# A change to a kernel

A Trainium2 kernel in raw Bass. Each change is traced through the code before it is run; then its result is given, and at the end why.

## The inputs

From the reference program:

~~~python
D_MODEL = 1024
BATCH = 1
SEQ = 128
DEPTH = 2
DEC_BATCH = 1
DEC_SEQ = 512
PAST_LEN = 128
GRID_W = 64
H_A = 4
D_A = 64
H_B = 4
D_B = 128
CONV_K = 5
CHUNK = 64
H_C = 4
D_C = 128
WIN_R = 8
WIN_C = 16
N_EXPERTS = 16
D_EXPERT = 1024
EC_FACTOR = 2
Q_BLOCK = 128
ROPE_BASE = 10000.0
EPS = 1e-6
NEG = -1e30
W_A = H_A * 2 * D_A
W_B = H_B * D_B
W_C = H_C * D_C
SPLIT_SIZES = (W_A, W_A, W_A,
               W_B, W_B, W_B, W_B,
               2 * H_B, 2 * H_B,
               W_C, W_C, W_C,
               D_MODEL, D_MODEL, D_MODEL)
D_IN = 3 * W_A + 4 * W_B + 4 * H_B + 3 * W_C + 3 * D_MODEL
kernel_name = 'hybrid_diffusion_prefix_trunk_step'
_drawn_inputs = setup_inputs
def setup_inputs(seed: int = 0) -> dict:
    key = jax.random.key(seed)
    keys = iter(jax.random.split(key, 40))
    def nrm(shape, scale):
        return jax.random.normal(next(keys), shape, jnp.float32) * scale
    D = D_MODEL
    dt = jnp.exp(jax.random.uniform(next(keys), (DEPTH, 2, H_B), jnp.float32, math.log(1e-3), math.log(1e-1)))
    return {
        'x_prompt': nrm((BATCH, SEQ, D), 1.0),
        'x_sample': nrm((DEC_BATCH, DEC_SEQ, D), 1.0),
        'c': nrm((DEC_BATCH, D), 1.0),
        'cache_diff_k': nrm((DEC_BATCH, DEPTH, PAST_LEN, H_A, 2 * D_A), 1.0),
        'cache_diff_v': nrm((DEC_BATCH, DEPTH, PAST_LEN, H_A, 2 * D_A), 1.0),
        'cache_na_k': nrm((DEC_BATCH, DEPTH, PAST_LEN, H_C, D_C), 1.0),
        'cache_na_v': nrm((DEC_BATCH, DEPTH, PAST_LEN, H_C, D_C), 1.0),
        'state_delta': nrm((DEC_BATCH, DEPTH, 2, H_B, D_B, D_B), 0.1),
        'c_ctx': nrm((D,), 1.0),
        'w_ada': nrm((DEPTH, D, 6 * D), 0.5 * D ** -0.5),
        'b_ada': nrm((DEPTH, 6 * D), 0.02),
        'g_norm1': 1.0 + nrm((DEPTH, D), 0.02),
        'g_norm2': 1.0 + nrm((DEPTH, D), 0.02),
        'w_in': nrm((DEPTH, D, D_IN), D ** -0.5),
        'conv_w': nrm((DEPTH, CONV_K, 3 * W_B), CONV_K ** -0.5),
        'a_log': jnp.log(jax.random.uniform(next(keys), (DEPTH, 2, H_B), jnp.float32, 1.0, 16.0)),
        'dt_bias': jnp.log(jnp.expm1(dt)),
        'g_onorm': 1.0 + nrm((DEPTH, D_B), 0.02),
        'lam_qk': nrm((DEPTH, 4, D_A), 0.1),
        'g_subln': 1.0 + nrm((DEPTH, 2 * D_A), 0.02),
        'rpb': nrm((DEPTH, H_C, 2 * WIN_R - 1, 2 * WIN_C - 1), 0.1),
        'w_br_a': nrm((DEPTH, W_A, D), W_A ** -0.5),
        'w_br_b': nrm((DEPTH, W_B, D), W_B ** -0.5),
        'w_br_c': nrm((DEPTH, W_C, D), W_C ** -0.5),
        'w_out': nrm((DEPTH, D, D), D ** -0.5),
        'w_router': nrm((DEPTH, D, N_EXPERTS), D ** -0.5),
        'w_e_gate': nrm((DEPTH, N_EXPERTS, D, D_EXPERT), D ** -0.5),
        'w_e_up': nrm((DEPTH, N_EXPERTS, D, D_EXPERT), D ** -0.5),
        'w_e_down': nrm((DEPTH, N_EXPERTS, D_EXPERT, D), D_EXPERT ** -0.5),
        'g_final': 1.0 + nrm((D,), 0.02),
    }
def setup_inputs(seed=0):
    import zlib
    import numpy as np
    out = dict(_drawn_inputs(seed))
    spreads = {}
    factors = {'cache_na_k': 3.719,
     'cache_na_v': 3.182,
     'state_delta': 3.342,
     'g_norm2': 6.615,
     'g_onorm': 8.0,
     'g_subln': 8.0,
     'rpb': 64.0,
     'g_final': 8.555}
    for name, (base, spread) in spreads.items():
        noise = np.random.default_rng([zlib.crc32(name.encode()), seed]).standard_normal(out[name].shape)
        drawn = base * np.exp(spread * noise) if base else spread * noise
        out[name] = __import__('jax').numpy.asarray(drawn.astype(out[name].dtype))
    for name, factor in factors.items():
        out[name] = (out[name] * factor).astype(out[name].dtype)
    return out
~~~

## The kernel

This version passes the check below. Parts that the changes do not touch are left out, as marked.

~~~python
import math
from contextlib import ExitStack
import numpy as np
import concourse.bass as bass
from concourse import mybir
F32 = mybir.dt.float32
U32 = mybir.dt.uint32
ALU = mybir.AluOpType
ACT = mybir.ActivationFunctionType
AX = mybir.AxisListType.X
P = 128
D = 1024
KD = D // P
DEPTH = 2
TS, TP = 512, 128
T = TS + TP
NT = T // P
NTS = TS // P
H = 4
BR = H * P
NE, DE = 16, 1024
SLS = 2 * TS // NE
SLP = 2 * TP // NE
SL = SLS + SLP
NPAIR = NE // 2
SLOTP = 32
NPT = NE * SLOTP // P
GRID_W = 64
GROWS = TS // GRID_W
WIN_R, WIN_C = 8, 16
# ... lines 31 to 44 left out
for _s in [("va", 0), ("qa", 0), ("kc", 0), ("ka", 0), ("qc", 0), ("vc", 0)] + [("g" + b, i) for b in "ab" for i in (0, 1)]:
# ... lines 46 to 58 left out
for _c, (_n, _i) in enumerate(PLAN):
# ... lines 60 to 64 left out
for _e in range(NE + 1):
    if _e < NE:
        MOE += [(_e, "g0"), (_e, "g1")]
    if _e:
        MOE += [(_e - 1, "d0"), (_e - 1, "d1")]
    if _e < NE:
        MOE += [(_e, "u0"), (_e, "u1")]
MOE_AT = {_m: _q for _q, _m in enumerate(MOE)}
# ... lines 73 to 94 stand in the diff
def unit_no(l, name, i=0, j=0):
    return FIRST_UNITS + l * LAYER_UNITS + UNIT_AT[name, i] + j
def chunk_no(l, name, i=0):
# ... lines 98 to 103 left out
            return "late_computed", 5 * (2 * l + i + 1)
        return "unit_computed", unit_no(l, name, i) + UNITS_OF[kind_of(name)]
    return "moe_computed", l * NMOE + q - PRE_CHUNKS + 1
# ... lines 107 to 118 stand in the diff
    i, j = np.arange(P)[:, None], np.arange(P)[None, :]
    put("ident", np.eye(P))
    put("tri", np.concatenate([i >= j, i <= j], 1) * 1.0)
    put("strict", np.concatenate([i > j, i < j], 1) * 1.0)
    put("blk16", (i // 16 == j // 16) * 1.0)
# ... lines 124 to 130 left out
    inv = (1.0 / (np.float32(10000.0) ** (np.arange(quarter, dtype=np.float32) / np.float32(quarter)))).astype(np.float32)
    t = np.arange(TS)
    pos = np.stack([t // GRID_W, t % GRID_W]).astype(np.float32)
    p = np.arange(P) % 64
    ang = (pos[p // 32, :] * inv[p % quarter][:, None]).astype(np.float32)
# ... lines 136 to 142 stand in the diff
NSTAGE = 8
STAGED = [len(range(_d, 5 * len(SPILLED), NSTAGE)) for _d in range(NSTAGE)]
STEPS = (5, 3, 2, 2, 2, 2, 2, 2, 2, 2, 2, 2, 2, 2, 2, 3)
GAPS = {("l2", _j): 5 for _j in range(8)}
GAPS |= {("kv", _t): 2 for _t in range(5)}
GAPS |= {(_i, _j): _q for _i in range(10) for _j, _q in enumerate(STEPS)}
# ... lines 149 to 160 left out
    at, left, out = iter(fill_units()), 0, {}
# ... lines 162 to 178 left out
def rotations():
    order = list(GAPS)
    drained = {(_n, _j): order.index(_g) for _g in order for _n, _i, _j in DRAINS[_g]}
    out, at = {}, 0
    for hook in HOOKS:
        ready = [u for u in ROTATED if u in drained and drained[u] < order.index(hook) - 1]
# ... lines 185 to 206 left out
class Chain:
    def __init__(self, eng, sem):
        self.eng, self.sem, self.n = eng, sem, 0
    def mark(self, ins):
        ins.then_inc(self.sem, 1)
        self.n += 1
    def wait(self):
        self.eng.wait_ge(self.sem, self.n)
    def link(self, ins):
        self.mark(ins)
        self.wait()
def build(nc, A, O):
    with ExitStack() as ctx:
        sig = Signals(nc, ctx)
        def sb(name, words):
            return ctx.enter_context(nc.sbuf_tensor(name, [P, words], F32))
        xT = sb("xT", KD * T)[:, :].rearrange("p (k t) -> p k t", k=KD)
        hT = sb("hT", KD * T)[:, :].rearrange("p (k t) -> p k t", k=KD)
        ring = sb("ring", RING * 4096)[:, :].rearrange("p (s w) -> p s w", s=RING)
        cst = sb("cst", CSTW)
# ... lines 227 to 230 left out
        mod = sb("mod", 96)[:, :].rearrange("p (m g) -> p m g", g=2)
# ... lines 232 to 243 left out
        ident = C("ident")
        def at(off, shape):
            n = int(np.prod(shape))
            v = arena[:, off:off + n]
            if len(shape) == 2:
                v = v.rearrange("p (a b) -> p a b", a=shape[0])
            if len(shape) == 3:
                v = v.rearrange("p (a b c) -> p a b c", a=shape[0], b=shape[1])
            return v
# ... lines 253 to 284 left out
        brs, brsp = at(15360, (2, TS)), at(16384, (H, TP))
        xtmp, xtmpp = at(0, (2, TS)), at(2 * TS, (H, TP))
        XE = [at(20992 + KD * (SLS + SLOTP) * i, (KD, SLS + SLOTP)) for i in range(2)]
        picked = [at(22528 + D * i, (D,)) for i in range(NROWS)]
        h2tok = at(15872, (NT, D))
        aff = at(25600, (NT, NE))
# ... lines 291 to 304 stand in the diff
        ps = [ctx.enter_context(nc.psum_tensor(f"unit{i}", [P, 512], F32)) for i in range(2)]
        W = [ctx.enter_context(nc.psum_tensor(f"work{i}", [P, 512], F32)) for i in range(6)]
# ... lines 307 to 312 stand in the diff
        def h4(ap):
            return ap[:, :].rearrange("p (h c) -> p h c", h=H)
        def tile_t(t):
            return slice(t * P, (t + 1) * P)
        GRP = ((0, slice(0, TS)), (1, slice(TS, T)))
# ... lines 318 to 328 left out
        slotu = ctx.enter_context(nc.sbuf_tensor("slotu", [P, SL + NE], U32))
        rank, token = slotu[0:NE, 0:SL], slotu[0:SL, SL:SL + NE]
        block = ctx.enter_context(nc.Block())
        @block.sync
        def _(sp):
# ... lines 334 to 337 left out
            def load(c, src, words=4096, n=512):
                slot_free(c)
                sp.dma_start(ring[:, c % RING, 0:words].rearrange("p (k n) -> p k n", n=n), src)\
                    .then_inc(sig[f"chunk{c % RING}_loaded"], 16)
            for l in range(DEPTH):
# ... lines 343 to 355 left out
                def store_plan(q):
# ... lines 357 to 360 left out
                    for j in range(5):
                        n = stage_no(name, i, j)
                        if (name, j) in ROTATED:
                            sp.wait_ge(sig["rotated"], len(ROTATED) * l + ROTATED.index((name, j)) + 1)
# ... lines 365 to 372 left out
                        src = stage[n % NSTAGE]
# ... lines 374 to 380 left out
                def back(dst, name, i, done):
                    sp.dma_start(dst, spill[l, (SPILLED + LATE).index((name, i))]).then_inc(sig[done], 16)
                def store_late(i):
                    to = spill[l, len(SPILLED) + i].rearrange("p (h t) -> p h t", h=H)
                    for j in range(5):
                        sp.wait_ge(sig["late_emptied"], 5 * (2 * l + i) + j + 1)
                        src, dst = lstage[i][j], to[:, j - 1, 0:TS] if j else to[:, :, TS:T]
# ... lines 388 to 437 left out
                for q, (e, part) in enumerate(MOE):
                    w = A[dict(g="w_e_gate", u="w_e_up", d="w_e_down")[part[0]]][l, e].rearrange("(k p) n -> p k n", p=P)
                    half = int(part[1])
# ... lines 441 to 447 stand in the diff
                    .then_inc(sig["cond_loaded"], 16)
            for l in range(DEPTH):
                if l:
                    pool.wait_ge(sig["logits_rowed"], l)
                rows = [(V_BADA, 48, A["b_ada"][l].rearrange("(m p) -> m p", p=P)),
# ... lines 453 to 455 left out
                for r, n, src in rows:
                    pool.dma_start(vrow[r:r + n, :], src).then_inc(sig["vectors_loaded"], 16)
                for j in range(CONV):
                    pool.dma_start(vrow[V_CONV + 12 * j:V_CONV + 12 * j + 12, :],
                                   A["conv_w"][l, j].rearrange("(c p) -> c p", p=P)).then_inc(sig["vectors_loaded"], 16)
# ... lines 461 to 468 left out
                pool.dma_start(wrt, A["w_router"][l].rearrange("(k p) n -> p k n", p=P)).then_inc(sig["small_loaded"], 16)
                if l:
                    pool.wait_ge(sig["x_added"], l * XADDS)
# ... lines 472 to 485 left out
                for i, (kk, vv) in enumerate((("cache_diff_k", "cache_diff_v"), ("cache_na_k", "cache_na_v"))):
                    if i:
                        pool.wait_ge(sig["state_stored"], 32 * (l + 1))
                    pool.dma_start(ctok[i], A[kk][0, l]).then_inc(sig[f"cache{i}_loaded"], 16)
                    pool.dma_start(cval[i], A[vv][0, l]).then_inc(sig[f"cache{i}_loaded"], 16)
                pool.wait_ge(sig["rpb_padded"], 16 * (l + 1))
                for h in range(H):
# ... lines 493 to 495 left out
                    if h >= 2:
                        pool.wait_ge(sig["bias_used"], NTS * (l * H + h - 1))
                    off = (l * H + h) * (2 * WIN_R - 1) * GRID_W * RPW + GRID_W - 1
                    src = bass.AP(scr.tensor, off, [[RPW - 1, GRID_W], [GRID_W * RPW, 2 * WIN_R - 1], [1, GRID_W]])
                    for rr in range(2):
                        pool.dma_start(b[rr * GRID_W:(rr + 1) * GRID_W, rr:rr + 2 * WIN_R - 1, :], src)\
                            .then_inc(sig[f"bias{h % 2}_loaded"], 16)
                    pool.wait_ge(sig[f"bias{h % 2}_loaded"], 32 * (l * H // 2 + h // 2 + 1))
# ... lines 504 to 517 stand in the diff
            tr = nc.tensor.transpose
            unit = [0]
            def begin(n):
# ... lines 521 to 523 left out
            def chunk_in(c):
                pe.wait_ge(sig[f"chunk{c % RING}_loaded"], 16 * (c // RING + 1))
# ... lines 526 to 528 left out
            def project(l, name, i, src, kk=KD, wait=None):
                c = chunk_no(l, name, i)
                w = chunk_in(c)
                bank = begin(unit_no(l, name, i))
                for m in range(4):
                    for k in range(kk):
                        if wait and m == 0:
                            pe.wait_ge(*wait(k))
# ... lines 537 to 539 left out
                for m in range(4):
                    bank = begin(unit_no(l, name, i, 1 + m))
# ... lines 542 to 556 left out
            def fold(l, a):
# ... lines 558 to 561 left out
                    last = mm(W[5][:, 2 * m:2 * m + 2], adarow[a >= 4][:, tile_t(m)], C("fold"), start=True, stop=True)
# ... lines 563 to 574 left out
            def fill_rows(l, name, i):
                w = chunk_in(chunk_no(l, name, i))
                bank = begin(unit_no(l, name, i))
# ... lines 578 to 585 left out
                for m in range(4):
                    bank = begin(unit_no(l, name, i, 1 + m))
# ... lines 588 to 651 left out
            for l in range(DEPTH):
# ... lines 653 to 810 left out
                for br in range(2):
# ... lines 812 to 827 left out
                    def scores(i):
# ... lines 829 to 832 left out
                        if h < 0:
                            for g in range(H):
                                for c in range(comps):
                                    rows = slice(c * kd, (c + 1) * kd)
# ... lines 837 to 865 left out
                    def weigh(h):
# ... lines 867 to 873 left out
                        else:
                            pe.wait_ge(sig["probs_copied"], NA * nb + 1 + NTS * (h + 1))
# ... lines 876 to 913 left out
                for half in range(2):
                    w = chunk_in(chunk_no(l, "wo", half))
                    bank = begin(unit_no(l, "wo", half))
# ... lines 917 to 921 left out
                    for m in range(4):
                        bank = begin(unit_no(l, "wo", half, 1 + m))
# ... lines 924 to 942 left out
                tr(W[4][0:NE, 0:TP], aff[:, NTS, :], ident).then_inc(sig["aff_turned"], 1)
                for t in range(NT):
                    for half in range(2):
                        n = 2 * NT * l + 2 * t + half
                        if n >= 2:
                            pe.wait_ge(sig["h2_copied"], n - 1)
                        for k in range(4):
                            last = tr(W[1 + half][:, tile_t(k)], hT[:, 4 * half + k, tile_t(t)], ident)
                        last.then_inc(sig["h2_turned"], 1)
# ... lines 952 to 989 stand in the diff
                        .rearrange("p a b -> p (a b)").rearrange("p (k n) -> p k n", n=D)
                    kind, half = part[0], int(part[1])
                    big, low = dict(g=(ps[0], W[3]), u=(ps[1], W[4]), d=(W[2], W[5]))[kind]
                    if half == 0 and l * NE + e:
# ... lines 994 to 997 left out
                        else:
                            pe.wait_ge(sig["left_copied"], l * NE + e)
                            pe.wait_ge(sig["right_copied"], l * NE + e)
# ... lines 1001 to 1004 left out
                    if kind == "d" and e == 0 and half == 0:
                        pe.wait_ge(sig["slots_ready"], 3 * l + 3)
                    for wide in ((True, False) if half == 0 else (False, True)):
                        for kk in range(4):
# ... lines 1009 to 1011 left out
                            for c in range(2 if wide else 4):
# ... lines 1013 to 1015 left out
                                else:
                                    last = mm(low[SLOTP * c:SLOTP * c + SLOTP, 0:256], xp,
                                              w[:, kk, 256 * c:256 * c + 256], start=k == 0, stop=k == KD - 1)
                    last.then_inc(sig["moe_computed"], 1)
                def turn_hidden(e):
# ... lines 1021 to 1027 stand in the diff
                        last = tr(W[1][:, tile_t(m)], hidp[:, tile_t(m)], ident)
                    last.then_inc(sig["hid_turned"], 1)
                turn_rows(0)
                for e in range(NE + 1):
                    if e < NE:
                        expert_chunk(e, "g0")
                    if e:
                        turn_hidden(e - 1)
                    if e < NE:
# ... lines 1037 to 1066 stand in the diff
                        modulate(l + 1, k // 2)
                norm_sum(2 * l + 2, KD - 1)
                if l + 1 < DEPTH:
                    for _ in fold(l + 1, 3):
                        pass
            pe.wait_ge(sig["h_scaled"], (2 * DEPTH + 1) * KD)
# ... lines 1073 to 1081 left out
        def _(act):
            a_ = nc.scalar.activation
            ch = Chain(act, sig["act_chain"])
            eps = C("eps")
            act.dma_start(xtok[:, 0:NTS, :], A["x_sample"][0].rearrange("(t p) d -> p t d", p=P))\
                .then_inc(sig["x_loaded"], 16)
            act.dma_start(xtok[:, NTS, :], A["x_prompt"][0]).then_inc(sig["x_loaded"], 16)
# ... lines 1089 to 1101 left out
            def fold(l, a):
# ... lines 1103 to 1105 left out
            def square(n, k):
                if k >= 2:
                    act.wait_ge(sig["square_summed"], n * KD + k - 1)
                a_(sqb[:, k % 2, :], xT[:, k, :], ACT.Square).then_inc(sig["squared"], 1)
            def root(n):
                act.wait_ge(sig["square_summed"], (n + 1) * KD)
                act.wait_ge(sig["consts_loaded"], 16)
                a_(rt[:, 0, 0:TS], W[0][:, :], ACT.Sqrt, bias=eps, scale=1.0 / D)
                a_(rt[:, 0, TS:T], W[1][:, 0:TP], ACT.Sqrt, bias=eps, scale=1.0 / D).then_inc(sig["rooted"], 1)
            def norm(l):
                for k in range(KD):
                    if l:
                        act.wait_ge(sig["x_added"], XADDS * l - KD + k + 1)
# ... lines 1119 to 1142 left out
            for l in range(DEPTH):
# ... lines 1144 to 1278 left out
                for br in range(2):
# ... lines 1280 to 1288 left out
                    def exps(i):
# ... lines 1290 to 1302 left out
                        elif br == 0:
                            for c in range(2):
                                a_(prob[p][:, c, 0:TS], s[c][:, :], ACT.Exp, bias=nm[p][:, c:c + 1], scale=0.125,
                                   accum_out=rs[p][:, c:c + 1])
                                last = a_(prob[p][:, c, TS:T], s[2][:, tile_t(c)], ACT.Exp, bias=nm[p][:, c:c + 1],
                                          scale=0.125, accum_out=rs[p][:, 2 + c:3 + c])
# ... lines 1309 to 1312 left out
                    def copy_probs(i):
                        h, qt = AUNITS[i]
                        act.wait_ge(sig["probs_turned"], NA * nb + i + 1)
                        if h < 0:
                            a_(aT[:, NTS, :], ps[0][:, :], ACT.Copy).then_inc(sig["probs_copied"], 1)
# ... lines 1318 to 1320 left out
                        a_(aT[:, 0:NTS, tile_t(qt)], h4(ps[0]), ACT.Copy).then_inc(sig["probs_copied"], 1)
                        if qt == NTS - 1:
                            act.wait_ge(sig["ctx_turned"], H * nb + h + 1)
                            a_(aT[:, NTS, :], ps[1][:, :], ACT.Copy).then_inc(sig["ctx_copied"], 1)
                    def copy_out(h):
                        act.wait_ge(sig["pv_computed"], NPV * nb + h + 2)
                        out = oaT if br == 0 else ocT
                        if h < 0:
                            a_(out[:, :, TS:T], h4(ps[1]), ACT.Copy).then_inc(sig["attn_out"], 1)
                        else:
                            a_(out[:, h, 0:TS], ps[1][:, :], ACT.Copy).then_inc(sig["attn_out"], 1)
                    def copy_late(j):
                        act.wait_ge(sig["late_computed"], 5 * nb + j + 1)
                        a_(lstage[br][j], ps[1][:, :], ACT.Copy).then_inc(sig["late_emptied"], 1)
# ... lines 1335 to 1358 left out
                for b, s in enumerate(BRANCHES):
                    for half in range(2):
                        g = 2 * b + half
                        act.wait_ge(sig[f"gate{half}_loaded"], 16 * (3 * l + b + 1))
# ... lines 1363 to 1370 left out
                        if g == 0:
# ... lines 1372 to 1374 left out
                            a_(rt1[:, :, TS:T], h4(W[4]), ACT.Sqrt, bias=eps, scale=1.0 / P).then_inc(sig["sub_rooted"], 1)
                act.wait_ge(sig["mod2_ready"], l + 1)
                def gate_units(name, i, j, half, v, gbase):
                    n = unit_no(l, name, i, j)
                    if half:
                        act.wait_ge(sig["x_added"], v)
                    bank = unit(n)
                    for k in range(4):
                        last = a_(xtmpp[:, k, :], bank[:, tile_t(k)], ACT.Copy,
                                  scale=mod[:, gbase + 4 * half + k, 1:2])
                    emptied(last)
                    for k in range(4):
                        emptied(a_(xtmp[:, k % 2, :], unit(n + 1 + k)[:, :], ACT.Copy,
                                   scale=mod[:, gbase + 4 * half + k, 0:1]))
                        act.wait_ge(sig["x_added"], v + 2 + k)
                        square(2 * l + 1, 4 * half + k)
                for half in range(2):
                    gate_units("wo", half, 0, half, XADDS * l + 5 * half, 16)
                root(2 * l + 1)
# ... lines 1394 to 1400 stand in the diff
                a_(aff, affs, ACT.Exp).then_inc(sig["logits_exp"], 1)
                for half in range(2 * NT):
                    n = 2 * NT * l + half
                    act.wait_ge(sig["h2_turned"], n + 1)
                    a_(h2tok[:, half // 2, (half % 2) * 512:(half % 2) * 512 + 512], W[1 + half % 2][:, :], ACT.Copy)\
                        .then_inc(sig["h2_copied"], 1)
# ... lines 1407 to 1413 stand in the diff
                    a_(XE[e % 2][:, 0:4, :], W[0][:, 0:n].rearrange("p (k s) -> p k s", k=4), ACT.Copy)
                    a_(XE[e % 2][:, 4:8, :], W[1][:, 0:n].rearrange("p (k s) -> p k s", k=4), ACT.Copy)\
# ... lines 1416 to 1422 left out
                def copy_turned(e):
                    act.wait_ge(sig["hid_turned"], l * NE + e + 1)
                    a_(hidT, W[0][:, :].rearrange("p (m h s) -> p m h s", m=4, h=2), ACT.Copy)
                    a_(hidTp, W[1][:, 0:256].rearrange("p (m q s) -> p m q s", m=2, q=4), ACT.Copy)\
# ... lines 1427 to 1437 stand in the diff
                    if e:
                        copy_turned(e - 1)
                    if e < NE:
                        gate_hidden(e)
                    if e:
# ... lines 1443 to 1448 stand in the diff
                t, half = n // 2, n % 2
                if t >= 2 and half == 0:
                    act.wait_ge(sig[f"y{t % 2}_stored"], 16 * (t // 2))
                a_(ytok[:, t % 2, 512 * half:512 * half + 512], W[2 + half][:, :], ACT.Copy).then_inc(sig["y_copied"], 1)
# ... lines 1453 to 1458 left out
            act.wait_ge(sig["new_k_stored"], 32 * DEPTH)
            act.wait_ge(sig["new_v_stored"], 32 * DEPTH)
            act.wait_ge(sig["state_stored"], 32 * DEPTH)
            act.wait_ge(sig["rpb_padded"], 16 * DEPTH)
        @block.vector
        def _(dve):
            v_ = nc.vector
            ch = Chain(dve, sig["vec_chain"])
            TT, TSC, STT = v_.tensor_tensor, v_.tensor_scalar, v_.scalar_tensor_tensor
# ... lines 1468 to 1484 left out
            dve.wait_ge(sig["consts_loaded"], 16)
            for l in range(DEPTH):
# ... lines 1487 to 1501 left out
                ch.wait()
                for i, s in enumerate(("qb", "kb", "vb")):
                    for h in range(H):
# ... lines 1505 to 1508 left out
                        src, dst = pre[:, (i % 2) * H + h, :], cvt[:, m % 2, :]
# ... lines 1510 to 1521 left out
                STT(gt2_, gt1_, -1.0, gt1_, ALU.mult, ALU.max).then_inc(sig["dt_abs"], 1)
# ... lines 1523 to 1646 left out
                for br in range(2):
# ... lines 1648 to 1658 left out
                    def maxima(i):
# ... lines 1660 to 1663 left out
                        if h < 0:
# ... lines 1665 to 1668 left out
                            scale = -0.125 if br == 0 else -P ** -0.5
                            mn = nmp.rearrange("p (g c) -> p g c", c=2)[:, :, 0:2 - br]
                            TSC(mn, m[:, :, 0:2 - br], scale, None, ALU.mult).then_inc(sig["maxima_ready"], 1)
                        elif br == 0:
# ... lines 1673 to 1677 left out
                            TSC(nm[p], mx[p][:, 2:4], -0.125, None, ALU.mult).then_inc(sig["maxima_ready"], 1)
                        else:
# ... lines 1680 to 1690 left out
                            TSC(nm[p][:, 0:1], mx[p][:, 0:1], -1.0, None, ALU.mult).then_inc(sig["maxima_ready"], 1)
                    def combine(i):
# ... lines 1693 to 1699 left out
                        if h < 0:
# ... lines 1701 to 1705 left out
                            if br == 0:
# ... lines 1707 to 1709 left out
                                TT(cm, pc[0], cm, ALU.add).then_inc(sig["probs_ready"], 1)
# ... lines 1711 to 1733 left out
                    ch.wait()
# ... lines 1735 to 1742 left out
                for b in range(3):
                    for half in range(2):
                        def merge(dst, gate, prod):
                            if b == 0:
                                TT(dst, gate, prod, ALU.mult).then_inc(sig["merged_ready"], 1)
                            else:
                                ch.link(TT(prod, gate, prod, ALU.mult))
                                TT(dst, dst, prod, ALU.add).then_inc(sig["merged_ready"], 1)
# ... lines 1751 to 1759 left out
                def add_x(n, half):
                    dve.wait_ge(sig["unit_emptied"], n + 1)
                    x = xT[:, 4 * half:4 * half + 4, :]
                    TT(x[:, :, TS:T], x[:, :, TS:T], xtmpp, ALU.add).then_inc(sig["x_added"], 1)
                    for k in range(4):
                        dve.wait_ge(sig["unit_emptied"], n + 2 + k)
                        TT(x[:, k, 0:TS], x[:, k, 0:TS], xtmp[:, k % 2, :], ALU.add).then_inc(sig["x_added"], 1)
                dve.wait_ge(sig["x_moved"], 16 * (2 * l + 2))
                for half in range(2):
                    add_x(unit_no(l, "wo", half), half)
                dve.wait_ge(sig["mod2_ready"], l + 1)
                dve.wait_ge(sig["x_added"], XADDS * l + 10)
# ... lines 1772 to 1777 stand in the diff
                lg = W[0][:, 0:NT * NE].rearrange("p (t e) -> p t e", t=NT)
                ch.link(v_.tensor_reduce(sof, lg, AX, ALU.max))
                TT(affs, lg, sof.unsqueeze(2).to_broadcast([P, NT, NE]), ALU.subtract).then_inc(sig["logits_shifted"], 1)
                ch.mark(v_.memset(picked[2][SLS:SLS + SLOTP, :], 0.0))
# ... lines 1782 to 1788 left out
                for cols, n, at0 in ((slice(0, TS), SLS, 0), (slice(TS, T), SLP, SLS)):
                    for i in range(n // 8):
                        src = affT if i else affK
                        top8, at8 = best[0:NE, at0 + 8 * i:at0 + 8 * i + 8], rank[:, at0 + 8 * i:at0 + 8 * i + 8]
                        ch.link(v_.max(top8, src[0:NE, cols]))
                        ch.link(v_.max_index(at8, top8, src[0:NE, cols]))
                        if i + 1 < n // 8:
                            ch.link(v_.match_replace(affT[0:NE, cols], top8, src[0:NE, cols], -1.0))
                v_.tensor_copy(slot[0:NE, 0:SLS], rank[:, 0:SLS])
                TSC(slot[0:NE, SLS:SL], rank[:, SLS:SL], float(TS), None, ALU.add).then_inc(sig["slots_ready"], 1)
# ... lines 1799 to 1819 stand in the diff
                    TT(hid, ps[1][:, :], hid, ALU.mult)
# ... lines 1821 to 1859 stand in the diff
         ("new_diff_v", (1, DEPTH, TP, H, P)), ("new_na_k", (1, DEPTH, TP, H, P)),
         ("new_na_v", (1, DEPTH, TP, H, P)), ("new_state_delta", (1, DEPTH, 2, H, P, P))]
def kernel(**inputs):
# ... lines 1863 to 1865 left out
    arrays, A, O = {}, {}, {}
    for name, a in list(inputs.items()) + [("consts", constants())]:
        a = np.ascontiguousarray(a)
        arrays[f"in_{name}"] = a
        A[name] = nc.dram_tensor(f"in_{name}", a.shape, F32, kind="ExternalInput").ap()
    for name, shape in _OUTS:
        O[name] = nc.dram_tensor(f"out_{name}", shape, F32, kind="ExternalOutput").ap()
# ... lines 1873 to 1875 left out
~~~

## The check

Each version is built for the chip and then run in the instruction-level simulator with its race detector on. The run must end, and the outputs must be finite and agree with the reference within bounds. A version can fail by a data race, a semaphore race, a deadlock, NaN or inf, wrong values, a read of memory that it has not written, or a refusal by the build. The simulator fills memory that was never written with NaN and refuses most reads of bytes that still belong to an earlier tile.

## Change 1, to the kernel above

~~~diff
--- before.py
+++ after.py
@@ -73,22 +73,8 @@
 NMOE = len(MOE)
 LAYER_CHUNKS = PRE_CHUNKS + NMOE
 FIRST_UNITS = KD + 2
-SIDE_SLOTS = [(_e, _w) for _e in range(1, NE + 1) for _w in "dm"]
-PASSES = [range(0, 4), range(4, 6), range(6, 8)]
-SIDE_WORK = [("scatter", _p, _k) for _p in range(2) for _k in range(KD)]
-SIDE, _at = {}, 0
-for _w in SIDE_WORK:
-    _at = max(_at, SIDE_SLOTS.index((2 * PASSES[_w[1]][-1] + 3, "d")))
-    SIDE[SIDE_SLOTS[_at] if _at < len(SIDE_SLOTS) else "rest", _w] = _at
-    _at += 1
-SIDE = [_s for _s in SIDE]
-SIDE_NO = {_w: _i for _i, (_s, _w) in enumerate(SIDE)}
 NROWS = 3
-XADDS = 10 + len(PASSES) * KD + 2
-def side_at(slot):
-    return [w for s, w in SIDE if s == slot]
-def side_before(e):
-    return sum(1 for s, w in SIDE if s != "rest" and s[0] < e)
+XADDS = 10 + KD
 assert PRE_CHUNKS % RING == 0 and NMOE % RING == 0
 def moe_no(l, e, part):
     return l * NMOE + MOE_AT[e, part]
@@ -107,12 +93,12 @@
 CST = {}
 _at = 0
 for _n, _w in [("ident", P), ("tri", 2 * P), ("strict", 2 * P), ("blk16", P), ("m32", P), ("m64", P), ("m128", P),
-               ("negm", GRID_W), ("cos", TS), ("sin", TS), ("eps", 1), ("fold", 2), ("iota", T)]:
+               ("negm", GRID_W), ("cos", TS), ("sin", TS), ("eps", 1), ("fold", 2)]:
     CST[_n] = (_at, _w)
     _at += _w
-CSTW = CST["iota"][0]
+CSTW = _at
 def constants():
-    c = np.zeros((P, CSTW + T), np.float32)
+    c = np.zeros((P, CSTW), np.float32)
     def put(name, a):
         o, w = CST[name]
         c[:, o:o + w] = a.reshape(P, w)
@@ -136,7 +122,6 @@
     sign = np.where((p // quarter) % 2 == 0, -1.0, 1.0)[:, None]
     put("cos", np.cos(ang))
     put("sin", np.sin(ang) * sign)
-    put("iota", np.broadcast_to(np.arange(T), (P, T)))
     put("eps", np.full((P, 1), EPS))
     put("fold", (np.arange(P)[:, None] % 32 == np.arange(2)[None, :]) * 1.0)
     return c
@@ -291,14 +276,12 @@
         affs = at(25680, (NT, NE))
         affK, affT = at(26240, (T,)), at(14464, (T,))
         best, slot = at(25760, (SL + 16,)), at(25856, (SL + 16,))
-        scol, pcol = at(25952, (2, NPAIR)), at(25968, (2, NPT))
-        iota = at(11264, (T,))
+        gsam, gpro = at(25952, (NE,)), at(25968, (NE,))
         hid, hidp = at(12288, (512,)), at(12800, (256,))
         hidT, hidTp = at(13056, (4, 2, SLS)), at(13568, (2, 4, SLOTP))
-        YP = [at(13824, (D,))] + [at(8192 + D * g, (D,)) for g in range(NPT - 1)]
-        Ysc = [at(14848, (D,))] + [at(D * j, (D,)) for j in range(NPAIR - 1)]
-        ST = hT[:, 0:7, :].rearrange("p k t -> p (k t)")[:, 0:NPAIR * TS].rearrange("p (j t) -> p j t", j=NPAIR)
-        STP = hT[:, 7, 0:NPT * TP].rearrange("p (j t) -> p j t", j=NPT)
+        Y = [at(D * i, (D,)) for i in range(NROWS)]
+        zeros = at(8192, (D,))
+        ysum = at(15872, (NT, D))
         xtok = at(0, (NT, D))
         crow = at(5120, (P,))
         ytok = at(0, (2, D))
@@ -307,6 +290,7 @@
         scr = nc.dram_tensor("rpb_scratch", [DEPTH, H * (2 * WIN_R - 1), GRID_W * (2 * GRID_W - 1)], F32).ap()
         spill = nc.dram_tensor("spill", [DEPTH, len(SPILLED) + len(LATE), P, H * T], F32).ap()
         h2rows = [nc.dram_tensor(f"h2_rows{l}", [T, D], F32).ap() for l in range(DEPTH)]
+        moesum = [nc.dram_tensor(f"moe_sum{l}", [T, D], F32).ap() for l in range(DEPTH)]
         xspill = nc.dram_tensor("x_spill", [DEPTH, P, KD * T], F32).ap()
         RPW = 2 * GRID_W - 1
         rpt = vrow[0:H * (2 * WIN_R - 1), 0:RPW]
@@ -441,7 +425,7 @@
                     load(l * LAYER_CHUNKS + PRE_CHUNKS + q, w[:, 4 * half:4 * half + 4, :], n=D)
         @block.gpsimd
         def _(pool):
-            pool.dma_start(cst[:, :], A["consts"][:, 0:CSTW]).then_inc(sig["consts_loaded"], 16)
+            pool.dma_start(cst[:, :], A["consts"]).then_inc(sig["consts_loaded"], 16)
             for i, n in enumerate(("c", "c_ctx", "g_final")):
                 src = A[n][0] if n == "c" else A[n]
                 pool.dma_start(crow[8 * i:8 * i + 8, :], src.rearrange("(k p) -> k p", p=P))\
@@ -504,14 +488,26 @@
                     b3 = b[:, 1:2 * WIN_R - 1, :]
                     pool.tensor_tensor(b3, b3, C("negm").unsqueeze(1).to_broadcast([P, 2 * WIN_R - 2, GRID_W]), ALU.add)\
                         .then_inc(sig["bias_ready"], 1)
-                pool.wait_ge(sig["h2_stored"], 16 * NT * (l + 1))
+                pool.wait_ge(sig["rows_moved"], 16 * NT * (2 * l + 1))
                 pool.wait_ge(sig["slots_ready"], 3 * l + 2)
-                for e in range(NE):
-                    if e >= NROWS:
-                        pool.wait_ge(sig["rows_turned"], l * NE + e - NROWS + 1)
-                    pool.indirect_dma_start(picked[e % NROWS][0:SL, :], None, h2rows[l],
-                                            bass.IndirectOffsetOnAxis(token[:, e:e + 1], 0))\
-                        .then_inc(sig[f"rows{e % NROWS}_loaded"], 16)
+                for e in range(NE + 2):
+                    if e < NE:
+                        if e >= NROWS:
+                            pool.wait_ge(sig["rows_turned"], l * NE + e - NROWS + 1)
+                        pool.indirect_dma_start(picked[e % NROWS][0:SL, :], None, h2rows[l],
+                                                bass.IndirectOffsetOnAxis(token[:, e:e + 1], 0))\
+                            .then_inc(sig[f"rows{e % NROWS}_loaded"], 16)
+                    if e == 1:
+                        for t in range(NT):
+                            pool.dma_start(moesum[l][tile_t(t), :], zeros).then_inc(sig["scattered"], 16)
+                    if e >= 2:
+                        s = e - 2
+                        pool.wait_ge(sig["left_copied"], l * NE + s + 1)
+                        pool.wait_ge(sig["right_copied"], l * NE + s + 1)
+                        pool.wait_ge(sig["scattered"], 16 * (l * (NT + NE) + NT + s))
+                        pool.indirect_dma_start(moesum[l], bass.IndirectOffsetOnAxis(token[:, s:s + 1], 0),
+                                                Y[s % NROWS][0:SL, :], None, compute_op=ALU.add)\
+                            .then_inc(sig["scattered"], 16)
         @block.tensor
         def _(pe):
             mm = nc.tensor.matmul
@@ -952,38 +948,20 @@
                 pe.wait_ge(sig["slots_ready"], 3 * l + 1)
                 tr(W[0][0:SL, 0:NE], slot[0:NE, 0:SL], ident[0:NE, 0:NE]).then_inc(sig["slot_turned"], 1)
                 pe.wait_ge(sig["h2_copied"], 2 * NT * (l + 1))
-                for i, src in enumerate((slot, best)):
-                    for c in range(2):
-                        mm(W[2][SLS * c:SLS * c + SLS, NE * i:NE * i + NE], src[0:NE, 0:SLS], ident[0:NE, 0:NE],
-                           start=True, stop=True)
-                    for c in range(4):
-                        last = mm(W[5][SLOTP * c:SLOTP * c + SLOTP, NE * i:NE * i + NE], src[0:NE, SLS:SLS + SLOTP],
-                                  ident[0:NE, 0:NE], start=True, stop=True)
+                for c in range(2):
+                    mm(W[2][SLS * c:SLS * c + SLS, 0:NE], best[0:NE, 0:SLS], ident[0:NE, 0:NE], start=True, stop=True)
+                for c in range(4):
+                    last = mm(W[5][SLOTP * c:SLOTP * c + SLOTP, 0:NE], best[0:NE, SLS:SLS + SLOTP],
+                              ident[0:NE, 0:NE], start=True, stop=True)
                 last.then_inc(sig["slot_turned"], 1)
                 pe.wait_ge(sig["slots_ready"], 3 * l + 2)
                 def turn_rows(e):
                     b = e % NROWS
                     pe.wait_ge(sig[f"rows{b}_loaded"], 16 * (l * len(range(b, NE, NROWS)) + e // NROWS + 1))
-                    side_free(side_before(e))
                     n = SLS + SLOTP
                     for k in range(KD):
                         last = tr(W[k // 4][:, n * (k % 4):n * (k % 4) + n], picked[b][0:n, tile_t(k)], ident[0:n, 0:n])
                     last.then_inc(sig["rows_turned"], 1)
-                def scatter(bank, part, k):
-                    for j in PASSES[part]:
-                        last = mm(bank[:, :], Ysc[j][:, tile_t(k)], ST[:, j, :],
-                                  start=j == PASSES[part][0], stop=j == PASSES[part][-1])
-                    last.then_inc(sig["scatter_computed"], 1)
-                def side_work(slot):
-                    for name, part, k in side_at(slot):
-                        side_free(SIDE_NO[name, part, k])
-                        e = 2 * PASSES[part][-1] + 2
-                        pe.wait_ge(sig["left_copied"], l * NE + e)
-                        pe.wait_ge(sig["right_copied"], l * NE + e)
-                        scatter(W[1], part, k)
-                def side_free(n):
-                    if n:
-                        pe.wait_ge(sig["x_added"], XADDS * l + 10 + n)
                 def expert_chunk(e, part):
                     n = moe_no(l, e, part)
                     w = chunk_in(l * LAYER_CHUNKS + PRE_CHUNKS + MOE_AT[e, part])\
@@ -1021,7 +999,6 @@
                     pe.wait_ge(sig["hid_ready"], l * NE + e + 1)
                     if l * NE + e:
                         pe.wait_ge(sig["hidT_ready"], l * NE + e)
-                    side_free(side_before(e + 1))
                     for m in range(4):
                         tr(W[0][:, tile_t(m)], hid[:, tile_t(m)], ident)
                     for m in range(2):
@@ -1037,30 +1014,23 @@
                         expert_chunk(e, "g1")
                     if e:
                         expert_chunk(e - 1, "d0")
-                        side_work((e, "d"))
                         expert_chunk(e - 1, "d1")
-                        side_work((e, "m"))
                     if e < NE:
                         expert_chunk(e, "u0")
                         if e + 1 < NE:
                             turn_rows(e + 1)
                         expert_chunk(e, "u1")
-                side_work("rest")
-                side_free(len(SIDE))
                 pe.wait_ge(sig["left_copied"], NE * (l + 1))
                 pe.wait_ge(sig["right_copied"], NE * (l + 1))
                 if l + 1 < DEPTH:
                     turn_vectors(l + 1)
-                for half in range(2):
-                    for k in range(4):
-                        for g in range(NPT):
-                            last = mm(W[3 + half][:, tile_t(k)], YP[g][:, tile_t(4 * half + k)], STP[:, g, :],
-                                      start=g == 0, stop=g == NPT - 1)
-                    last.then_inc(sig["scatter_computed"], 1)
+                pe.wait_ge(sig["rows_moved"], 32 * NT * (l + 1))
                 for k in range(KD):
-                    if k >= 1:
+                    if k >= 2:
                         pe.wait_ge(sig["x_added"], XADDS * (l + 1) - KD + k - 1)
-                    scatter(W[2 + 2 * (k % 2)], 2, k)
+                    for t in range(NTS):
+                        tr(W[2 + 2 * (k % 2)][:, tile_t(t)], ysum[:, t, tile_t(k)], ident)
+                    tr(W[3 + 2 * (k % 2)][:, 0:TP], ysum[:, NTS, tile_t(k)], ident).then_inc(sig["sum_turned"], 1)
                     if k:
                         norm_sum(2 * l + 2, k - 1)
                     if k % 2 and l + 1 < DEPTH:
@@ -1394,7 +1364,6 @@
                 shift(2 * l + 1, 24)
                 a_(stat[:, 95:96], eps, ACT.Exp)
                 act.wait_ge(sig["logits_rowed"], l + 1)
-                act.dma_start(iota, A["consts"][:, CSTW:CSTW + T]).then_inc(sig["iota_loaded"], 16)
                 a_(affT[0:NE, 0:TS], W[2][0:NE, :], ACT.Copy)
                 a_(affT[0:NE, TS:T], W[3][0:NE, 0:TP], ACT.Copy).then_inc(sig["logits_copied"], 1)
                 act.wait_ge(sig["logits_shifted"], l + 1)
@@ -1407,7 +1376,7 @@
                     if half % 2:
                         act.wait_ge(sig["h2_copied"], n + 1)
                         act.dma_start(h2rows[l][tile_t(half // 2), :], h2tok[:, half // 2, :])\
-                            .then_inc(sig["h2_stored"], 16)
+                            .then_inc(sig["rows_moved"], 16)
                 def keep_rows(e):
                     act.wait_ge(sig["rows_turned"], l * NE + e + 1)
                     n = 4 * (SLS + SLOTP)
@@ -1427,11 +1396,15 @@
                         .then_inc(sig["hidT_ready"], 1)
                 def copy_left(e):
                     act.wait_ge(sig["moe_computed"], moe_no(l, e, "d1") + 1)
-                    r, rp = SLS * (e % 2), SLOTP * (e % 4)
-                    a_(Ysc[e // 2][r:r + SLS, 0:512], W[2][0:SLS, :], ACT.Copy)
+                    n = l * NE + e
+                    if e >= NROWS:
+                        act.wait_ge(sig["scattered"], 16 * (n - NROWS + 1 + NT * (l + 1)))
+                    y = Y[e % NROWS]
+                    a_(y[0:SLS, 0:512], W[2][0:SLS, :], ACT.Copy, scale=gsam[0:SLS, e:e + 1])
                     for c in range(2):
-                        last = a_(YP[e // 4][rp:rp + SLOTP, 256 * c:256 * c + 256],
-                                  W[5][SLOTP * c:SLOTP * c + SLOTP, 0:256], ACT.Copy)
+                        r = slice(SLOTP * c, SLOTP * c + SLOTP)
+                        last = a_(y[SLS:SLS + SLOTP, 256 * c:256 * c + 256], W[5][r, 0:256], ACT.Copy,
+                                  scale=gpro[r, e:e + 1])
                     last.then_inc(sig["left_copied"], 1)
                 keep_rows(0)
                 for e in range(NE + 1):
@@ -1443,6 +1416,9 @@
                         copy_left(e - 1)
                     if e + 1 < NE:
                         keep_rows(e + 1)
+                act.wait_ge(sig["scattered"], 16 * (NE + NT) * (l + 1))
+                for t in range(NT):
+                    act.dma_start(ysum[:, t, :], moesum[l][tile_t(t), :]).then_inc(sig["rows_moved"], 16)
                 norm(l + 1)
             for n in range(2 * NT):
                 act.wait_ge(sig["y_turned"], n + 1)
@@ -1772,6 +1748,7 @@
                 norm_scale(2 * l + 1, lambda k, g: amod[:, 1, k, g:g + 1])
                 for b in range(2):
                     ch.mark(v_.memset(picked[b][SLS:SLS + SLOTP, :], 0.0))
+                v_.memset(zeros, 0.0)
                 ch.mark(v_.memset(best[0:NE, SL:SL + 16], 0.0))
                 ch.link(v_.memset(slot[0:NE, SL:SL + 16], 0.0))
                 dve.wait_ge(sig["logits_computed"], l + 1)
@@ -1799,21 +1776,8 @@
                 dve.wait_ge(sig["slot_turned"], 2 * l + 1)
                 v_.tensor_copy(token, W[0][0:SL, 0:NE]).then_inc(sig["slots_ready"], 1)
                 dve.wait_ge(sig["slot_turned"], 2 * l + 2)
-                for c in range(2):
-                    r = slice(SLS * c, SLS * c + SLS)
-                    ch.mark(v_.tensor_copy(scol[r], W[2][r, 0:2 * NE].rearrange("p (v j c) -> p v j c", v=2, c=2)[:, :, :, c]))
-                for c in range(4):
-                    r = slice(SLOTP * c, SLOTP * c + SLOTP)
-                    ch.mark(v_.tensor_copy(pcol[r], W[5][r, 0:2 * NE].rearrange("p (v g c) -> p v g c", v=2, c=4)[:, :, :, c]))
-                ch.wait()
-                dve.wait_ge(sig["iota_loaded"], 16 * (l + 1))
-                dve.wait_ge(sig["h2_copied"], 2 * NT * (l + 1))
-                for j in range(NPAIR):
-                    TSC(ST[:, j, :], iota[:, 0:TS], scol[:, 0, j:j + 1], scol[:, 1, j:j + 1], ALU.is_equal, ALU.mult)
-                for g in range(NPT):
-                    last = TSC(STP[:, g, :], iota[:, TS:T], pcol[:, 0, g:g + 1], pcol[:, 1, g:g + 1],
-                               ALU.is_equal, ALU.mult)
-                last.then_inc(sig["slots_ready"], 1)
+                v_.tensor_copy(gsam, W[2][:, 0:NE])
+                v_.tensor_copy(gpro, W[5][:, 0:NE]).then_inc(sig["slots_ready"], 1)
                 def gate_up(e):
                     dve.wait_ge(sig["moe_computed"], moe_no(l, e, "u1") + 1)
                     dve.wait_ge(sig["hid_gated"], l * NE + e + 1)
@@ -1821,39 +1785,31 @@
                     TT(hidp, W[4][:, 0:256], hidp, ALU.mult).then_inc(sig["hid_ready"], 1)
                 def copy_right(e):
                     dve.wait_ge(sig["moe_computed"], moe_no(l, e, "d1") + 1)
-                    r, rp = SLS * (e % 2), SLOTP * (e % 4)
-                    v_.tensor_copy(Ysc[e // 2][r:r + SLS, 512:1024], W[2][SLS:2 * SLS, :])
+                    n = l * NE + e
+                    dve.wait_ge(sig["slots_ready"], 3 * (l + 1))
+                    if e >= NROWS:
+                        dve.wait_ge(sig["scattered"], 16 * (n - NROWS + 1 + NT * (l + 1)))
+                    y = Y[e % NROWS]
+                    TSC(y[0:SLS, 512:1024], W[2][SLS:2 * SLS, :], gsam[SLS:2 * SLS, e:e + 1], None, ALU.mult)
                     for c in range(2, 4):
-                        last = v_.tensor_copy(YP[e // 4][rp:rp + SLOTP, 256 * c:256 * c + 256],
-                                              W[5][SLOTP * c:SLOTP * c + SLOTP, 0:256])
+                        r = slice(SLOTP * c, SLOTP * c + SLOTP)
+                        last = TSC(y[SLS:SLS + SLOTP, 256 * c:256 * c + 256], W[5][r, 0:256], gpro[r, e:e + 1], None,
+                                   ALU.mult)
                     last.then_inc(sig["right_copied"], 1)
-                def add_scattered(n, bank, k):
-                    dve.wait_ge(sig["scatter_computed"], (XADDS - 10) * l + n + 1)
-                    if n >= KD:
-                        dve.wait_ge(sig["x_added"], XADDS * l + 10 + (n - KD if n < 2 * KD else KD + k) + 1)
-                    x = xT[:, k, 0:TS]
-                    STT(x, bank[:, :], mod[:, 40 + k, 0:1], x, ALU.mult, ALU.add).then_inc(sig["x_added"], 1)
-                def side_add(slot):
-                    for name, part, k in side_at(slot):
-                        add_scattered(KD * part + k, W[1], k)
                 for e in range(NE + 1):
                     if e:
-                        side_add((e, "d"))
                         copy_right(e - 1)
-                        side_add((e, "m"))
                     if e < NE:
                         gate_up(e)
-                side_add("rest")
                 if l + 1 < DEPTH:
                     keep_vectors(l + 1)
-                for half in range(2):
-                    dve.wait_ge(sig["scatter_computed"], (XADDS - 10) * l + 2 * KD + half + 1)
-                    for k in range(4):
-                        x = xT[:, 4 * half + k, TS:T]
-                        last = STT(x, W[3 + half][:, tile_t(k)], mod[:, 40 + 4 * half + k, 1:2], x, ALU.mult, ALU.add)
+                for k in range(KD):
+                    dve.wait_ge(sig["sum_turned"], KD * l + k + 1)
+                    for g, cols in GRP:
+                        x = xT[:, k, cols]
+                        last = STT(x, W[2 + g + 2 * (k % 2)][:, 0:cols.stop - cols.start], mod[:, 40 + k, g:g + 1], x,
+                                   ALU.mult, ALU.add)
                     last.then_inc(sig["x_added"], 1)
-                for k in range(KD):
-                    add_scattered(2 * KD + 2 + k, W[2 + 2 * (k % 2)], k)
                 dve.wait_ge(sig["x_added"], XADDS * (l + 1))
             norm_scale(2 * DEPTH, lambda k, g: ccol[:, 16 + k:17 + k])
 _OUTS = [("y_prompt", (1, TP, D)), ("y_sample", (1, TS, D)), ("new_diff_k", (1, DEPTH, TP, H, P)),
~~~

### Trace

**Step 1. Hunks in order.**
- Constants: SIDE tables go and XADDS becomes 10+KD = 18. "iota" leaves CST. CSTW is the same width, since iota came last.
- Arena: scol/pcol become gsam 25952..25968 and gpro 25968..25984. Y is 0..3072, zeros 8192..9216, ysum 15872..20992. YP, Ysc, ST, STP and iota go.
- DRAM: moesum per layer, [640, 1024].
- Pool: full const load, a wait on "rows_moved", and a loop of NE+2 trips with gathers, five zero stores and scatter-adds on "scattered".
- PE: gates turned into W[2] and W[5]; side scatters go; tail transposes of ysum into W[2..5] with "sum_turned".
- ACT: iota load gone, stores counted in "rows_moved", scaled copy_left, ysum loads.
- DVE: memset of zeros, gsam/gpro copies, scaled copy_right, one tail loop.

**Step 2. x_added count.** add_x gives 1+4 per half, so 10. The tail gives one per k, so 8. The total 18 equals XADDS. ACT norm waits XADDS*l-KD+k+1: for l=1, k=0 that is 11, the first tail add; for k=7 it is 18. The final DVE wait is 18*(l+1). All can be met.

**Step 3. rows_moved.** Layer 0: five h2 stores give 80, and pool waits 16*5*1 = 80. Five ysum loads give 160, and PE waits 32*5 = 160. Layer 1: pool waits 240 and PE 320. Could a ysum load help meet the 80? ACT issues them only after all scatters, which follow pool's wait. Each wait equals everything issued so far, so partial DMA increments cannot mislead it.

**Step 4. scattered.** Layer 0: zero stores issue at e=1, giving 80. At e=2, s=0, pool waits 16*(0+5+0) = 80, so zeroing has landed before the first add. s=1 waits 96 and s=15 waits 320. Layer 1, s=0 waits 16*(21+5) = 416 = 336+80. Adds into the same rows are therefore serial, which the Trainium skill's DMA page demands of accumulating DMAs on the same bytes: wait for the earlier semaphore.

copy_left at l=0, e=3 waits 16*(3-2+5) = 96, scatter 0 complete, before rewriting Y[0]. Scatter 1 cannot issue before the same 96, so no other increment fills it. At l=1, e=3, n=19: 16*(17+10) = 432 = 336+80+16. At e=15, n=31: 16*(29+10) = 624 = 336+80+13*16, scatter 12, the last owner of Y[0]. copy_right uses the same formula. ACT's end wait of 336*(l+1) matches 21 DMAs per layer.

**Step 5. Can pool's order lock the ring?** Gather e+1 follows scatter e-2, which needs d1(e-2) and both copies. PE runs d1(e-2) in trip e-1, and turn_rows(e+1) only in trip e, after it. copy_left(e-1) in ACT trip e needs scatter e-4, which pool issues in its trip e-2, needing copies of e-4 and rows_turned e-4. Last: scatter 15 issues at e=17 on copies of expert 15 and does not depend on the tail. Vector loads for layer 1 come after it in pool order and need only logits_rowed. There is no cycle.

**Step 6. Scatter indices.** `token[:, s:s+1]` holds 80 rows: 64 of 0..511, and 16 with TS added. match_replace removes each chosen value between rounds, so an expert names a row once. The skill's DMA page warns that a repeated index loses addends; none appears within one DMA, barring exact ties. The add is issued from gpsimd, the queue that page permits for accumulate. Source `Y[..][0:SL,:]` is [80,1024], wholly written by ACT (columns 0:512) and DVE (512:1024), and both waits precede the scatter.

**Step 7. Gates.** PE writes best, slots 0..63, into W[2] partitions 0..63 and again 64..127; W[5] gets slots 64..95 on all four 32-groups. Columns 80..95 of best are memset to 0, so nothing is unwritten. d output in W[2] rows 64c holds columns 512c, so ACT's `gsam[0:SLS]` and DVE's `gsam[SLS:2*SLS]` line up. For c=3, W[5] and gpro use 96..128 and land at y[64:96, 768:1024]. Start partitions are 0/32/64/96. DVE has one PSUM input and one pointer scalar: legal.

Is gsam visible? The third slots_ready increment sits on the gpro copy behind it. DVE waits 3*(l+1). ACT is covered by PE's wait `3 * l + 3` before the first d chunk.

**Step 8. zeros.** The memset has no increment of its own, but later DVE instructions on that FIFO carry slots_ready, and pool waits 3*l+2. Layer 1 reuse follows the full scattered wait. Earlier owners of 8192..9216 are in lines left out; DVE has passed every wo unit by this point.

**Step 9. W[0]/W[1] after side_free goes.** turn_rows(e+1) overwrites what turn_hidden(e-1) wrote; d chunks of e-1 run between and need hidT. turn_hidden(e-1) overwrites turn_rows(e), and g0(e) reads the copied XE first. W[1] no longer holds scatter results, so the removed waits guarded nothing that remains. turn_rows(0) follows slots_ready 3l+2 and h2_copied.

**Step 10. Tail.** ysum lies on h2tok, whose stores finished before any gather. hT is no longer overwritten. PE k=0 uses W[2],W[3] and k=1 W[4],W[5]. Down results were evacuated (left/right_copied); W[3]/W[4] were read before hid_ready. k=2 waits 18(l+1)-7, the add of k=0; k=7 waits for the add of k=5. Banks read by DVE, `W[2 + g + 2 * (k % 2)]`, match.

Does fold, which writes W[5], meet DVE's read? The final fold(l+1,3) follows norm_sum(k=7), which should rest on the square made after x_added for k=7. Folds inside modulate at odd k, and turn_vectors' bank, are in lines left out, so W[5] at k=1,3,5 cannot be closed on the page. The printed lines show no collision.

**Step 11. Other reuse.** ytok 0..2048 overlaps Y, but is written after all scatters. Y's first write follows add_x, the last reader of xtmp. XE starts at 20992, exactly where ysum ends. hid to hidTp span 12288..13824, clear of all.

**Step 12. Weighing.** Counts, ring reuse, index uniqueness and gate alignment all close. The riskiest new access is the DRAM accumulate across experts, closed by `pool.wait_ge(sig["scattered"], 16 * (l * (NT + NE) + NT + s))`. The residual doubt is W[5] against the hidden folds, and the hidden owner of the zeros bytes. The forecast is a pass.

Verdict before the run: it passes the check (chance of passing: 80 in 100).

### Result

The version failed with a data race.

~~~text
PsumBankConflict: PSUM bank conflict (core 0): PE WRITE(work5) and the earlier DVE READ(work5) both use PSUM bank 7, partitions 0-31, and nothing orders them: the earlier instruction is DVE instruction #1087 and engine PE is only synchronized with DVE instructions through #1085.
Prior Instruction I-19775 : DVE TensorScalarPtr out=[dt.float32@xT_set+2432:[[5120, 128], [1, 128]]] in=[dt.float32@work5_set:[[512, 128], [1, 128]], dt.float32@mod_set+87:[[96, 128], [1, 1]], dt.float32@xT_set+2432:[[5120, 128], [1, 128]]] op0=AluOpType.mult reverse0=False op1=AluOpType.add reverse1=False apply_transpose=False is_tensor_scalar_addr=False is_scalar_tensor_tensor=True is_tensor_tensor_scan=False negate_second_output=False  update:S[x_added]++1
Current Instruction I-7999 :  PE Matmult wait:S[mod_ready]>=12 out=[dt.float32@work5_set:[[512, 128], [1, 2]]] in=[dt.float32@cst_set+2241:[[2243, 128], [1, 2]], dt.float32@arena_set+7680:[[26880, 128], [1, 128]]] start_tensor_calc=True stop_tensor_calc=True tile_size=(128, 128) tile_position=(0, 0) 
~~~

## Trying a fix

The message sets a two-column PE write of work5, reading arena column 7680 and the fold constant, against a DVE read of work5. In the DVE line, xT+2432 is 3*640+512 and mod+87 is 2*(40+3)+1, so it is the tail add of k=3, g=1. PE knows DVE only through #1085, the k=2 add. The PE write is `fold`, likely called inside `modulate(l + 1, 1)`, which follows the k=3 transposes at once. Before the change the tail left `W[5]` to the folds; `tr(W[3 + 2 * (k % 2)]...` now claims it for every odd k. A wait before the fold would leave the reverse hazard, a later transpose over unread fold results. The prompt part should leave `W[5]`: `W[3]` can hold it for every k, once the previous add has read it. All odd k are mended together.

~~~diff
--- before.py
+++ after.py
@@ -1031,5 +1031,7 @@
                     for t in range(NTS):
                         tr(W[2 + 2 * (k % 2)][:, tile_t(t)], ysum[:, t, tile_t(k)], ident)
-                    tr(W[3 + 2 * (k % 2)][:, 0:TP], ysum[:, NTS, tile_t(k)], ident).then_inc(sig["sum_turned"], 1)
+                    if k:
+                        pe.wait_ge(sig["x_added"], XADDS * (l + 1) - KD + k)
+                    tr(W[3][:, 0:TP], ysum[:, NTS, tile_t(k)], ident).then_inc(sig["sum_turned"], 1)
                     if k:
                         norm_sum(2 * l + 2, k - 1)
@@ -1808,5 +1810,5 @@
                     for g, cols in GRP:
                         x = xT[:, k, cols]
-                        last = STT(x, W[2 + g + 2 * (k % 2)][:, 0:cols.stop - cols.start], mod[:, 40 + k, g:g + 1], x,
+                        last = STT(x, W[3 if g else 2 + 2 * (k % 2)][:, 0:cols.stop - cols.start], mod[:, 40 + k, g:g + 1], x,
                                    ALU.mult, ALU.add)
                     last.then_inc(sig["x_added"], 1)
~~~

The tail no longer touches `W[5]`. For layer 0 the new wait at k=1 asks for 18-8+1 = 11, the add of k=0, which needs only the `sum_turned` already posted, so there is no cycle, and no count changes. The new risk is a left-out use of `W[3]` by `modulate` or `norm_sum`; the failing version already wrote `W[3]` at k=2 without complaint, which speaks against it. A second fault in layer 1 could still show. Chance of passing: 84 in 100.

The patched version passed the check.

The run confirms that the tail passes the check once it stays off `W[5]`; the patched version was not run on a chip. The patch cures the fault and gives up alternating prompt banks: each prompt transpose after the first waits for the previous add. "needs only the `sum_turned` already posted" is false: that add also follows `keep_vectors(l + 1)`. "follows the k=3 transposes at once" is also false: `norm_sum(2 * l + 2, k - 1)` stands between them. That `modulate` steps the fold, and that a later transpose could overwrite unread fold results, both rest on lines left out.

## Why change 1 failed

When two engines use the same quadrant of a PSUM bank, something must order one access before the other; here the fold's write had to come after DVE's read of the sums. The rule is in the message, and the Trainium skill's PSUM page states it for silicon: engines overlapping on one bank and quadrant raise `PSUM_COLLISION` and can corrupt data. The old tail was protected because its sums used `W[2]`, `W[3]` and `W[4]`. A fold landing early would overwrite sums not yet read. A chip is exposed; no chip run is shown.

The trace in hindsight. Step 10 failed. It named the place, "W[5] at k=1,3,5 cannot be closed on the page", and then wrote "The printed lines show no collision". Step 12 turned that open hazard into a residual doubt and forecast a pass.

The printed lines gave strong warning. `modulate(l + 1, k // 2)` runs after the transposes of odd k, with only `norm_sum` of k-1 between. The tail's `x_added` wait reaches only k-2, and no printed wait covers the add of k. `for _ in fold(l + 1, 3)` shows that fold is a generator, which hints that other parts are stepped elsewhere. The removed tail's freedom from `W[5]` was a protection that the trace never listed.

The list in step 10 also stops too early: `if k % 2` holds at k=7 as well, and `modulate` runs there before `norm_sum` of k=7, so that trip needed the same question, though whether that call writes `W[5]` is not printed. The patched version takes all four odd trips off the bank.

Step 5 is loosely worded. The gather in pool's trip e-2 waits for `rows_turned` to reach l * NE + e-4, which means the rows of expert e-5; "rows_turned e-4" is right as a count but not as an expert. Its verdict of no cycle stands.

To carry over. When a rewritten loop takes a PSUM bank that the old loop left alone, list every helper called inside the loop that reads or writes that bank, and check that each of its accesses is ordered against the current trip's accesses by other engines, not only against those of one or two trips before. Where that order is missing, add it or keep the loop off the bank.
